# A change to a kernel

A Trainium2 kernel in raw Bass. Each change is traced through the code before it is run; then its result is given, and at the end why.

## The inputs

From the reference program:

~~~python
D_MODEL = 1024
BATCH = 1
SEQ = 512
DEPTH = 1
HEAD_DIM = 64
ATT_WIDTH = D_MODEL // 2
RWKV_WIDTH = D_MODEL - ATT_WIDTH
ATT_HEADS = ATT_WIDTH // HEAD_DIM
RWKV_HEADS = RWKV_WIDTH // HEAD_DIM
MIX_WIDTH = ATT_WIDTH + RWKV_WIDTH
DILATED_PATTERNS = ((128, 1), (512, 4), (2048, 16))
DECAY_LORA = 64
AAA_LORA = 64
GATE_LORA = 128
SHIFT_WIDTH = 3 * RWKV_WIDTH + DECAY_LORA + AAA_LORA + GATE_LORA
IN_WIDTH = 3 * ATT_WIDTH + SHIFT_WIDTH
PEER_N_KEYS = 128
PEER_N_EXPERTS = PEER_N_KEYS * PEER_N_KEYS
PEER_HEADS = 8
PEER_KEY_DIM = 256
PEER_TOPK = 16
PEER_TOKEN_BLOCK = 128
NORM_EPS = 1e-6
LNX_EPS = 64e-5
MASK_VALUE = -1e30
RET_W = 3 * D_MODEL // 8
RET_HEADS = RET_W // HEAD_DIM
HGRN_W = 3 * D_MODEL // 8
HGRN_HEADS = HGRN_W // HEAD_DIM
HGRN_DK = HEAD_DIM
GLA_W = D_MODEL // 4
GLA_HEADS = GLA_W // HEAD_DIM
GLA_DK = HEAD_DIM // 2
GLA_QK = GLA_HEADS * GLA_DK
GLA_GATE_RANK = 16
GLA_TAU = 16.0
D_MIX = RET_W + HGRN_W + GLA_W
CHUNK = 64
ROPE_BASE = 10000.0
def setup_inputs(seed=0):
    out = dict(first_inputs(seed))
    for name, value in second_inputs(seed + 1).items():
        if name != "x":
            out[name + "_2"] = value
    return out
def setup_inputs(seed=0):
    import zlib
    import numpy as np
    out = dict(_drawn_inputs(seed))
    spreads = {}
    factors = {'norm1_g': 4.017,
     'q_norm_g': 8.0,
     'k_norm_g': 8.0,
     'w_decay_up': 6.894,
     'k_k': 3.93,
     'k_a': 3.237,
     'lnx_g': 8.0,
     'lnx_b': 8.0,
     'norm2_g': 8.0,
     'peer_w_query': 3.061,
     'peer_sub_keys1': 3.006,
     'peer_sub_keys2': 3.229,
     'peer_u': 3.38,
     'peer_v': 3.004,
     'norm_mix_2': 5.812,
     'norm_ffn_2': 6.405,
     'ret_norm_2': 8.0,
     'hgrn_norm_2': 8.0,
     'gla_ba_2': 8.0,
     'gla_norm_2': 8.0,
     'router_group_b_2': 8.0,
     'router_expert_b_2': 34.868,
     'norm_final_2': 8.861}
    for name, (base, spread) in spreads.items():
        noise = np.random.default_rng([zlib.crc32(name.encode()), seed]).standard_normal(out[name].shape)
        drawn = base * np.exp(spread * noise) if base else spread * noise
        out[name] = jnp.asarray(drawn.astype(out[name].dtype))
    for name, factor in factors.items():
        out[name] = (out[name] * factor).astype(out[name].dtype)
    return out
~~~

## The kernel

This version passes the check below. Parts that the changes do not touch are left out, as marked.

~~~python
from contextlib import ExitStack
import math
import numpy as np
import concourse.bass as bass
from concourse import mybir
ALU = mybir.AluOpType
ACT = mybir.ActivationFunctionType
AX = mybir.AxisListType
F32 = mybir.dt.float32
F32R = mybir.dt.float32r
I32 = mybir.dt.int32
U32 = mybir.dt.uint32
P = 128
S = 512
TT = S // P
D = 1024
KD = D // P
HD = 64
NEG_LOG_DECAY = math.exp(-0.5)
N_KEYS, PEER_HEADS, TOPK = 128, 8, 16
HK = PEER_HEADS * TOPK
N_EXPERTS, N_GROUPS, PER_GROUP, D_EXPERT = 32, 4, 8, 256
NR = N_GROUPS + N_EXPERTS
MOE_T = 64
MOE_EXTRA = 16
MOE_PAIRS = (N_EXPERTS + MOE_EXTRA) // 2
MOE_PLAIN = N_EXPERTS - MOE_EXTRA
# ... lines 28 to 45 left out
RC = 64
# ... lines 47 to 100 left out
class Core:
    def __init__(self, nc, dram, ctx):
        self.nc, self.dram, self.ctx = nc, dram, ctx
        self.names = {}
        self.retired, self.cleared = [], []
        self.bank = [ctx.enter_context(nc.psum_tensor(f"bank{i}", [P, S], F32)) for i in range(8)]
    def sb(self, name, shape, dt=F32, ctx=None, side=None):
        n = self.names[name] = self.names.get(name, 0) + 1
        name = name if n == 1 else f"{name}_{n}"
        return (ctx or self.ctx).enter_context(self.nc.sbuf_tensor(name, shape, dt, side=side))
    def sems(self, ctx, *names):
        held = ExitStack()
        found = []
        for name in names:
            n = self.names[name] = self.names.get(name, 0) + 1
            found.append(held.enter_context(self.nc.semaphore(name if n == 1 else f"{name}_{n}")))
        ctx.callback(self.retire, found, held)
        return found if len(found) > 1 else found[0]
# ... lines 119 to 135 left out
        at = VEC_AT[name][0]
# ... lines 137 to 152 left out
        self.core, self.items, self.issued = core, items, 0
# ... lines 154 to 171 left out
def repeat(ap, n):
    return ap.unsqueeze(2).to_broadcast([ap.shape[0], ap.shape[1], n])
def tiled(ap, n):
    return ap.unsqueeze(1).to_broadcast([ap.shape[0], n, ap.shape[1]])
def allocate(core):
    nc = core.nc
    core.x = core.sb("x", [P, KD, S])
    core.vec = core.sb("vec", [P, NVEC])
    core.ident = core.sb("ident", [P, P])
    core.ones = core.sb("ones", [P, P])
    core.headones = core.sb("headones", [P, P])
    core.mod = core.sb("mod", [P, 12 * KD])
    core.gain = core.sb("gain", [P, 4 * KD])
    core.root = core.sb("root", [P, S])
    core.h_rows = nc.dram_tensor("h_rows_kept", (S, D), F32, kind="Internal").ap()
    core.x_kept = nc.dram_tensor("x_kept", (P, KD * S), F32, kind="Internal").ap()
    core.cond_kept = nc.dram_tensor("cond_kept", (1, D), F32, kind="Internal").ap()
    core.answered = nc.dram_tensor("answered", (2 * S, D), F32, kind="Internal").ap()
# ... lines 190 to 198 left out
class Modulation:
    FIRST, NEEDED, QUARTERS = 28, 16, 64
    def __init__(self, core, st):
        self.core, self.at, self.conds = core, {}, [None, core.sb("cond_2", [P, D], ctx=st)[:, :]]
        self.dotted, self.added = core.sems(st, "mod_dotted", "mod_added")
        self.parts_added, self.next = 0, 0
    def lend(self, st, first, last, slots):
        loaded = [self.core.sems(st, f"mod_loaded{i}") for i in range(len(slots))]
        for n in range(first, last):
            i, turn = (n - first) % len(slots), (n - first) // len(slots)
            self.at[n] = slots[i], loaded[i], 16 * (turn + 1), n - len(slots) if turn else None
# ... lines 210 to 230 left out
        core = self.core
        dve.wait_ge(self.dotted, hi)
        at = VEC_AT["ada_b"][0]
# ... lines 234 to 242 left out
class LaterModulation:
    FIRST, LAST, PLACES = 64, 96, 3
    AT = [14 + 13 * j // 8 for j in range(32)]
    def __init__(self, core, st):
        self.core, self.made = core, 0
        flat_x = core.x[:, :, :].rearrange("p k t -> p (k t)")
        self.x, self.rows, self.cond = flat_x, [flat_x[:, i * D:i * D + D] for i in range(self.PLACES)], flat_x[:, self.PLACES * D:(self.PLACES + 1) * D]
        self.kept, self.back, self.cond_loaded, self.dotted, self.added = core.sems(st, "x_kept", "x_back", "cond_loaded", "later_dotted", "later_added")
        self.loaded = core.sems(st, *[f"later_loaded{i}" for i in range(self.PLACES)])
        self.rejoined = core.sems(st, "rows_rejoined")
# ... lines 253 to 255 left out
    def begin(self, sp, scaled):
        sp.wait_ge(self.kept, 16)
        sp.wait_ge(scaled, KD)
        sp.dma_start(self.cond, self.core.cond_kept.rearrange("a n -> (a n)").partition_broadcast(P)).then_inc(self.cond_loaded, 16)
# ... lines 260 to 287 left out
        core, lo, hi = self.core, self.FIRST, self.LAST
        at = VEC_AT["ada_b"][0]
# ... lines 290 to 294 left out
def stage_first(core, zr, qk, v, h, m, bias, bias_loaded):
    nc, ring, x, bank = core.nc, core.ring, core.x, core.bank
# ... lines 297 to 311 left out
    with ExitStack() as st:
# ... lines 313 to 325 left out
        in_loaded, c_loaded, c2_loaded, c_squashed, squared, summed, logged, inverted, scaled, shifted = core.sems(
            st, "in_loaded", "c_loaded", "c2_loaded", "c_squashed", "squared", "norm_summed", "logged", "inverted", "norm_scaled", "shifted")
        x_loaded, w_first = core.sems(st, "x_loaded0", "x_loaded1"), core.sems(st, "w_first0", "w_first1")
        r_upper, r_split, w_upper, w_split, chunk_used, bank_full = core.sems(
            st, "r_upper", "r_split", "w_upper", "w_split", "chunk_used", "bank_full")
        stay_ready, gains_ready, copied, stayed, left, emptied = core.sems(
            st, "stay_ready", "gains_ready", "qk_copied", "stayed", "left", "z_emptied")
        q_squared, q_summed, q_logged, q_inverted, q_normed = core.sems(
            st, "q_squared", "q_summed", "q_logged", "q_inverted", "q_normed")
        with nc.Block() as block:
            @block.sync
            def _(sp):
                core.clear_used(sp)
                first_half, last_half = slice(0, HALF), slice(HALF, KD)
# ... lines 340 to 344 left out
                def weights(part, sems):
                    for i in range(2):
                        src = ring.items[i].rearrange("(k p) n -> p k n", p=P)
                        sp.dma_start(ring.view(i)[:, part, :], src[:, part, :]).then_inc(sems[i], 16)
# ... lines 349 to 376 left out
            def _(pe):
# ... lines 378 to 382 left out
                for c, (i, k) in enumerate(CHUNKS):
                    kind, _, tiles = PLAN[i]
                    if k == 0 and i >= 2:
                        pe.wait_ge(copied, n_of("qk", i - 1))
# ... lines 387 to 394 left out
                    for f in range(tiles):
                        mine = slice(f * P, f * P + P)
                        for j, (w, r) in enumerate(((w_lo, r_hi), (w_hi, r_lo), (w_hi, r_hi))):
                            a, b = (r[:, k, mine], w[:, c % CH, :]) if kind == "v" else (w[:, c % CH, mine], r[:, k, :])
# ... lines 399 to 403 left out
                    if c in SUM_AT:
# ... lines 405 to 408 left out
                        else:
                            pe.wait_ge(copied, 4)
                        pe.matmul(sum_bank[j % 2][:, :], core.headones[:, :], sq(j), start=True, stop=True).then_inc(q_summed, 1)
            @block.scalar
            def _(act):
                for to, name in ((core.ident, "ident"), (core.ones, "ones"), (core.headones, "headones")):
                    act.dma_start(to[:, :], core.dram[name]).then_inc(in_loaded, 16)
                def row(k):
                    act.wait_ge(scaled, k + 1)
                    act.activation(h[:, k, :], h[:, k, :], ACT.Identity, bias=shift[:, k:k + 1]).then_inc(shifted, 1)
                    act.wait_ge(shifted, k + 1)
                    act.activation(r_hi[:, k, :], h[:, k, :], ACT.Copy).then_inc(r_upper, 1)
                def upper(c):
# ... lines 422 to 429 left out
                    act.activation(w_hi[:, c % CH, 0:w.shape[2]], w[:, k, :], ACT.Copy).then_inc(w_upper, 1)
                def copy_qk(j):
                    act.wait_ge(chunk_used, FIRST_TWO - 1 + j // 4)
                    act.activation(qk[:, j, :], tile_bank(j // 4, j % 4)[:, :], ACT.Copy).then_inc(copied, 1)
                def square_qk(j):
                    act.wait_ge(copied, j + 1)
                    act.activation(sq(j), qk[:, j, :], ACT.Square).then_inc(q_squared, 1)
                def evacuate(i):
# ... lines 438 to 445 left out
                    for f in range(tiles):
                        act.activation(zr[:, at + f, :], tile_bank(i, f)[:, :], ACT.Copy, scale=stay[:, at + f:at + f + 1]).then_inc(stayed, 1)
# ... lines 448 to 477 left out
                for f in (0, 2):
                    act.wait_ge(bank_full, f + 1)
                    act.activation(v[:, f, :], tile_bank(ITEMS - 1, f)[:, :], ACT.Copy)
            @block.vector
            def _(dve):
                def scale(k):
                    dve.scalar_tensor_tensor(out=h[:, k, :], in0=x[:, k, :], scalar=gain[:, k:k + 1], in1=rms[:, :],
                                             op0=ALU.mult, op1=ALU.mult).then_inc(scaled, 1)
# ... lines 486 to 563 left out
def stage_project(core, first, plan, rhs, only_dve=False, norm=None, root=None, router=None, ahead=None, later=None, rest=None):
# ... lines 565 to 572 left out
    with ExitStack() as st:
        r_hi, r_lo = [core.sb(n, [P, KD, S], F32R, ctx=st) for n in ("rhs_hi", "rhs_lo")]
        w_hi, w_lo = [core.sb(n, [P, CH, S], F32R, ctx=st) for n in ("w_hi", "w_lo")]
        r_upper, r_split, w_upper, w_split, chunk_used, act_emptied, dve_emptied = core.sems(
            st, "r_upper", "r_split", "w_upper", "w_split", "chunk_used", "act_emptied", "dve_emptied")
        low_summed, high_summed = core.sems(st, "low_rows_summed", "high_rows_summed")
        bank_full, scaled, shifted, squared, summed, logged = core.sems(st, "bank_full", "norm_scaled", "shifted", "squared", "norm_summed", "logged")
# ... lines 580 to 582 left out
        def evacuate(eng, i, mine, emptied):
            if i < len(items) - 1:
                eng.wait_ge(chunk_used, (i + 1) * KD)
            for f, rows, width, evac in items[i][1]:
                if mine(f):
# ... lines 588 to 590 left out
        def by_chunk(eng, split, mine, emptied):
            for i in range(len(items)):
                for k in range(KD):
                    if k == CH and i >= 1:
                        evacuate(eng, i - 1, mine, emptied)
                    split(i, k)
            evacuate(eng, len(items) - 1, mine, emptied)
        with nc.Block() as block:
            @block.sync
            def _(sp):
# ... lines 601 to 607 left out
                if rest is not None:
                    rest.begin(sp, scaled)
# ... lines 610 to 618 left out
            def _(act):
                def upper(i, k):
# ... lines 621 to 625 left out
                    act.activation(w_hi[:, c % CH, 0:w.shape[2]], w[:, k, :], ACT.Copy).then_inc(w_upper, 1)
                def row(k):
                    if norm is not None:
                        act.wait_ge(scaled, k + 1)
                        act.activation(rhs[:, k, :], rhs[:, k, :], ACT.Identity, bias=norm[1][:, k:k + 1]).then_inc(shifted, 1)
                        act.wait_ge(shifted, k + 1)
                    act.activation(r_hi[:, k, :], rhs[:, k, :], ACT.Copy).then_inc(r_upper, 1)
# ... lines 633 to 665 left out
            def _(dve):
# ... lines 667 to 674 left out
                def split(i, k):
                    if norm is not None and i == 0:
                        for n in range(0 if k == 0 else k + ROWS - 1, min(k + ROWS, KD)):
                            dve.scalar_tensor_tensor(out=rhs[:, n, :], in0=core.x[:, n, :], scalar=norm[0][:, n:n + 1], in1=core.root[:, :],
                                                     op0=ALU.mult, op1=ALU.mult).then_inc(scaled, 1)
# ... lines 680 to 745 left out
                    pe.wait_ge(dve_emptied, n_dve[0])
                    pe.wait_ge(low_summed, 3)
                    pe.matmul(core.bank[0][:, :], core.ones[:, :], rhs[:, 0, :], start=True, stop=False)
                    pe.wait_ge(high_summed, 3)
                    pe.matmul(core.bank[0][:, :], core.ones[:, :], rhs[:, 4, :], start=False, stop=True).then_inc(summed, 1)
                if router is not None:
                    router.score(pe, rhs, dve_emptied, sum(n_dve))
def copy_to(dest):
    def evac(eng, psum, f):
        d = dest(f)
        if eng.engine == mybir.EngineType.Activation:
            return eng.activation(d, psum, ACT.Copy)
        return eng.tensor_copy(d, psum)
    return evac
BIASES = 3
def attention_bias(core, st):
    lent = core.ring.slots[:, 1:3, :].rearrange("p r n -> p (r n)")
    return ([lent[:, j * TT * S:(j + 1) * TT * S].rearrange("p (i t) -> p i t", i=TT) for j in range(BIASES)],
            core.sems(st, *[f"bias_loaded{j}" for j in range(BIASES)]))
def stage_attention(core, qk, v, att, m, bias, bias_loaded):
    nc, bank = core.nc, core.bank
    HEADS, SCORES = 8, 4
    GROUPS = [(p, i) for p in range(HEADS // 2) for i in range(TT)]
    UNITS = [(2 * p + h, i) for p, i in GROUPS for h in range(2)]
# ... lines 770 to 784 stand in the diff
                core.clear_used(sp)
                sp.dma_start(core.cond_kept, m.conds[1][0:1, :]).then_inc(cond_kept, 16)
                for h in range(BIASES, HEADS):
                    earlier = h - BIASES
                    sp.wait_ge(biased, PAIR * (earlier // 2) + PAIR - 1 + earlier % 2)
                    sp.dma_start(bias[h % BIASES], core.dram["att_bias"][h, :, :, :]).then_inc(bias_loaded[h % BIASES], 16)
                for j in range(BIASES):
                    sp.wait_ge(bias_loaded[j], 16 * len(range(j, HEADS, BIASES)))
                sp.wait_ge(cond_kept, 16)
            @block.tensor
            def _(pe):
                def scores(g):
                    p, i = GROUPS[g]
                    if g >= 2:
                        pe.wait_ge(biased, 2 * g - 2)
                    for h, part in ((0, 0), (1, 1), (0, 1), (1, 0)):
                        at = i * P + part * HD
                        mm = pe.matmul(score_bank(2 * g + h)[half_rows(part), :], qk[half_rows(h), p, at:at + HD], qk[half_rows(h), 4 + p, :],
                                       start=True, stop=True)
                    mm.then_inc(scored, 1)
                def turn(u):
                    pe.wait_ge(raised, u + 1)
                    if u >= 2:
                        pe.wait_ge(copied, u - 1)
# ... lines 809 to 855 stand in the diff
                    if u >= SCORES:
                        dve.wait_ge(turned, u - SCORES + 1)
                    dve.tensor_tensor(score[:, u % SCORES, :], score_bank(u)[:, :], bias[h % BIASES][:, i, :], ALU.add).then_inc(biased, 1)
# ... lines 859 to 889 stand in the diff
    for name, n in VEC_COLS:
        flat = a[name].reshape(-1)
        if name in ("q_norm_g", "k_norm_g"):
            flat = np.tile(flat, 2)
        cols.append(flat.reshape(n, P).T)
    rows = lambda name: a[name][0]
    dram = {"vec": np.concatenate(cols, 1), "xT": a["x"][0].T, "positions": a["positions_2"]}
    halves = [rows(src).T.reshape(-1, 2, P, D).transpose(0, 2, 1, 3).reshape(-1, P, 2 * D) for src in ("ada_w", "w_ada_2")]
    dram["ada_rows"] = np.concatenate(halves)
    dram["c_rows"] = np.stack([a["c"].reshape(-1), a["c_2"].reshape(-1)])
    for name, src in (("w_in", "w_in"), ("w_in2", "w_in_2"), ("w_out", "w_out"),
                      ("w_out2", "w_out_2"), ("w_query", "peer_w_query"), ("g_up", "g_up"), ("wa2", "gla_wa2_2")):
        dram[name] = rows(src)
    gate_up = np.concatenate([rows("expert_w_gate_2"), rows("expert_w_up_2")], 2)
    experts = np.concatenate([w.reshape(N_EXPERTS, -1, P, w.shape[2]).transpose(0, 2, 1, 3).reshape(N_EXPERTS * P, -1)
                              for w in (gate_up, rows("expert_w_down_2"))], 1)
    for u in range(MOE_UNITS):
        dram[f"experts{u}"] = experts[:, u * MOE_UNIT:(u + 1) * MOE_UNIT]
    dram["decay_up"] = np.concatenate(list(rows("w_decay_up")), 1)
    dram["a_up"] = np.concatenate(list(rows("a_gate_up")), 1)
    dram["keys"] = np.concatenate([rows("peer_sub_keys1").T, rows("peer_sub_keys2").T], 1)
    dram["uv"] = np.concatenate([rows("peer_u"), rows("peer_v")], 1)
    dram["router_w"] = np.concatenate([rows("router_group_w_2"), rows("router_expert_w_2")], 1)
# ... lines 913 to 915 left out
def build(nc, dram, out):
    with ExitStack() as ctx:
        core = Core(nc, dram, ctx)
# ... lines 919 to 925 left out
        core.ring = WeightRing(core, [in1[i] for i in IN1_ORDER] + cuts(dram["w_out"], [512] * 2)
                               + cuts(dram["w_query"], [512] * 4) + [in2[i] for i in IN2_ORDER] + [None]
                               + cuts(dram["w_out2"], [512] * 2))
        allocate(core)
        mixed = core.sb("mixed", [P, KD, S])
        first_block(core, 0, mixed)
        second_block(core, 13, mixed, out)
        core.give_back()
def first_block(core, first, mixed):
    with ExitStack() as held:
        m = Modulation(core, held)
        with ExitStack() as st:
            zr = core.sb("zr", [P, 14, S], ctx=st)
            with ExitStack() as s2:
# ... lines 940 to 942 left out
                stage_first(core, zr, qk, v, mixed, m, bias, bias_loaded)
                stage_attention(core, qk, v, mixed, m, bias, bias_loaded)
            stage_rwkv(core, zr, mixed, m)
        stage_residual(core, first + 7, mixed, core.mod[:, 16:24], later=m)
    stage_peer(core, first + 9, mixed)
def stage_rwkv(core, zr, mixed, m):
    nc = core.nc
    R, K, V = 0, 4, 8
    with ExitStack() as st:
# ... lines 952 to 956 left out
        stage_rwkv_scan(core, zr, sig, a, kk, sel, restart, mixed, m)
def stage_rwkv_scan(core, zr, sig, a, kk, sel, restart, mixed, m):
    nc, bank = core.nc, core.bank
    R, K, V = 0, 4, 8
    ROUNDS, NC, NL = 8, S // RC, len(RLEVELS)
    PAIRS = ROUNDS // 2
    lam = NEG_LOG_DECAY
    UNITS, OPENING = 2 * ROUNDS, 6
    M_FIRST, M_LAST = m.FIRST, m.QUARTERS // 2
    units_of_level = lambda l: range(8 + 2 * l, min(10 + 2 * l, UNITS))
    with ExitStack() as st:
# ... lines 968 to 993 left out
        (lora_loaded, restart_loaded, squashed, halved, unit_full, unit_raised, fixed, made, kk_squared, kk_full, clamped, kk_logged,
         inverted, kk_scaled, sel_made, x_reloaded) = core.sems(
# ... lines 996 to 1001 left out
        (g_loaded, gate_raised, gate_squashed, centre_made, cols_made, y_centred, squared, sq_summed, logged, rooted, rated, bonus_scaled,
         keyed, weighed, b_summed, b_copied, bonused, normed, added, g_full, g_copied) = core.sems(
            st, "g_loaded", "gate_raised", "gate_squashed", "centre_made", "cols_made", "y_centred", "squared", "sq_summed", "var_logged",
            "rooted", "rated", "bonus_scaled", "keyed", "weighed", "b_summed", "b_copied", "bonused", "normed", "added", "g_full", "g_copied")
        (tables, eyes, summed, raised, ops_dve, ops_pool, turned, turn_out, grams, gram_out, xs_full, xs_out, z_full, z_out, w_full, w_out,
         end_full, end_out, gain_out, u_full, u_out, s_full, state_out, held_out, y_full, y_copied, y_added) = core.sems(
# ... lines 1008 to 1014 left out
        half_rows = lambda j: slice(HD * j, HD * j + HD)
        units = lambda ap: ap.rearrange("p (u t) -> p u t", t=RC)
        chunk = lambda ap, c, h: ap[half_rows(h), c * RC:c * RC + RC]
# ... lines 1018 to 1041 left out
        with nc.Block() as block:
            @block.sync
            def _(sp):
# ... lines 1045 to 1054 left out
                sp.wait_ge(unit_raised, UNITS)
# ... lines 1056 to 1065 left out
            def _(dve):
                def prelude(n, part):
# ... lines 1068 to 1075 left out
                    elif part == 1:
                        dve.wait_ge(summed, at + 2)
                        dve.scalar_tensor_tensor(out=units(e1), in0=repeat(total[:, :], RC), scalar=-0.5, in1=units(e1),
# ... lines 1079 to 1090 left out
                    elif part == 3:
                        dve.wait_ge(raised, 4 * n + 1)
                        dve.wait_ge(kk_scaled, f + 1)
                        dve.scalar_tensor_tensor(out=alpha, in0=kk[:, f, :], scalar=-1.0, in1=p_prev, op0=ALU.mult, op1=ALU.mult).then_inc(ops_dve, 1)
                    elif part == 4:
                        dve.wait_ge(ops_pool, 2 * n + 1)
                        dve.wait_ge(raised, 4 * n + 3)
# ... lines 1098 to 1111 left out
                def level(n, l, h):
# ... lines 1113 to 1119 left out
                    one = columns(mask_of(n, 2 + l), m, early).unsqueeze(1).to_broadcast([P, TT, RC // (2 * m), m])
                    dve.tensor_tensor(to, ps, one, ALU.mult).then_inc(z_out, 1)
                def chain(n, hs):
# ... lines 1123 to 1126 left out
                    mine = slice(c * RC, c * RC + RC)
                    here = gain[:, mine]
# ... lines 1129 to 1138 left out
                    else:
                        dve.wait_ge(u_full, 7 * n + k)
                        dve.tensor_tensor(u_sb[:, mine], U_BANK[:, 0:HD], y0[:, mine], ALU.add).then_inc(u_out, 1)
# ... lines 1142 to 1145 left out
                def gains(n):
                    dve.wait_ge(end_full, 3 * n + 3)
                    dve.wait_ge(raised, 4 * n + 4)
                    part = slice(1, NC) if rev_of(n) else slice(0, NC - 1)
                    dve.tensor_tensor(units(gain)[:, part, :], units(bank[END_BANK[2]][:, :])[:, part, :], repeat(step[:, n % 2, 0:NC - 1], HD),
                                      ALU.mult).then_inc(gain_out, 1)
                def add_y(n):
                    if n >= 0 and rev_of(n):
                        y = mixed[:, 4 + pair_of(n), :]
# ... lines 1155 to 1157 left out
                def columns_of_output():
                    dve.scalar_tensor_tensor(out=centre[:, :], in0=core.headones[:, :], scalar=-1.0 / HD, in1=core.ident[:, :],
# ... lines 1160 to 1260 left out
                dve.tensor_tensor(mixed[:, 4 + last, :], gate[last], rstd[last], ALU.mult)
            @block.gpsimd
            def _(pool):
# ... lines 1264 to 1270 left out
                def reads(n):
                    pool.wait_ge(raised, 4 * n + 2)
# ... lines 1273 to 1300 left out
                for f in range(PAIRS - 1):
                    pool.wait_ge(added, f + 1)
                    pool.wait_ge(g_copied, f + 1)
                    pool.tensor_tensor(mixed[:, 4 + f, :], gate[f], rstd[f], ALU.mult)
            @block.scalar
            def _(act):
                def decays(n, part):
                    at, prev, sign = (e2, e1, lam) if rev_of(n) else (e1, e2, -lam)
                    if part == 0:
                        act.wait_ge(summed, 7 * n + 4)
                        act.activation(p_prev, prev, ACT.Exp, scale=sign).then_inc(raised, 1)
                        if n >= 1:
                            act.wait_ge(ops_pool, 2 * n)
                        act.activation(p_at, at, ACT.Exp, scale=sign).then_inc(raised, 1)
                    else:
                        act.activation(p_inv, at, ACT.Exp, scale=-sign).then_inc(raised, 1)
                        act.wait_ge(summed, 7 * n + 5)
                        act.activation(step[:, n % 2, 0:NC - 1], step[:, n % 2, 0:NC - 1], ACT.Exp, scale=-0.5 * lam).then_inc(raised, 1)
                def copy_y(n):
                    if n >= 0 and not rev_of(n):
                        act.wait_ge(y_full, n + 1)
                        act.activation(mixed[:, 4 + pair_of(n), :], Y_BANK[:, :], ACT.Copy).then_inc(y_copied, 1)
# ... lines 1323 to 1341 left out
                act.activation(low[HD:P, :], zr[HD:P, 12, :], ACT.Copy).then_inc(squashed, 1)
# ... lines 1343 to 1358 left out
                for n in range(ROUNDS):
                    early, late = early_late(n)
                    for j in turns_of(n):
                        to = (vN[pair_of(n) % 2], alphaN, betaN[n % 2], kappaN)[j]
                        act.wait_ge(turned, turn_no(n, j))
                        act.activation(to, bank[TURN_BANK[j]][:, :], ACT.Copy).then_inc(turn_out, 1)
# ... lines 1365 to 1368 left out
                    act.activation(xs, bank[7][:, :], ACT.Copy).then_inc(xs_out, 1)
                    for l, m in enumerate(RLEVELS):
                        for h in range(2):
                            whole = slice(h * 4 * RC, (h + 1) * 4 * RC)
                            act.wait_ge(w_full, 2 * NL * n + 2 * l + h + 1)
                            if l == 0:
                                act.activation(inv[:, whole], w_bank[h][:, 0:4 * RC], ACT.Copy).then_inc(w_out, 1)
                                act.activation(invT[:, whole], w_bank[h][:, 4 * RC:8 * RC], ACT.Copy).then_inc(w_out, 1)
                            else:
                                if l < NL - 1:
                                    act.activation(columns(inv[:, whole], m, early), compact(w_bank[h][:, 0:2 * RC], m), ACT.Copy).then_inc(w_out, 1)
                                act.activation(columns(invT[:, whole], m, late), compact(w_bank[h][:, 4 * RC:6 * RC], m), ACT.Copy).then_inc(w_out, 1)
# ... lines 1381 to 1391 left out
                    for j, to in enumerate((ahat, y0)):
                        act.wait_ge(end_full, 3 * n + j + 1)
                        act.activation(to, bank[END_BANK[j]][:, :], ACT.Copy).then_inc(end_out, 1)
                act.activation(core.root[:, 0:1], core.ones[:, 0:1], ACT.Ln)
                for what, f in SIDE:
# ... lines 1397 to 1404 left out
                    elif what == "bonus":
                        act.wait_ge(b_summed, f + 1)
                        act.activation(bonus[f], side_bank((what, f))[:, :], ACT.Copy).then_inc(b_copied, 1)
                    else:
                        act.wait_ge(g_full, f + 1)
                        act.activation(gate[f], side_bank((what, f))[:, :], ACT.Copy).then_inc(g_copied, 1)
# ... lines 1411 to 1414 left out
            def _(pe):
                def turn(n, j):
                    f = pair_of(n)
                    src = (zr[:, V + f, :], alpha, beta, kappa)[j]
                    if j >= 1:
                        pe.wait_ge(ops_dve, 3 * n + j)
                    if n >= 1:
                        if j == 2:
                            pe.wait_ge(end_out, 2 * n)
                        elif j == 3:
                            pe.wait_ge(gain_out, n)
                    for c in range(NC):
                        for h in range(2):
                            mm = pe.matmul(chunk(bank[TURN_BANK[j]], c, h), chunk(src, c, h), core.ident[half_rows(h), half_rows(h)], start=True, stop=True)
                    mm.then_inc(turned, 1)
                def gram(n, g):
# ... lines 1431 to 1433 left out
                    if g - 1 in turns_of(n):
                        pe.wait_ge(turn_out, turn_no(n, g - 1))
# ... lines 1436 to 1439 left out
                def xs_products(n):
                    pe.wait_ge(turn_out, turn_no(n, 3))
# ... lines 1442 to 1446 left out
                def part_product(out, lhs, rhs, m, half, q):
                    for i in range(TT):
                        c = q * TT + i
                        for h in range(2):
                            if half is None:
                                mm = pe.matmul(chunk(out, i, h), chunk(lhs, c, h), chunk(rhs, c, h), start=True, stop=True)
                            else:
                                mm = pe.matmul(compact(out[half_rows(h), i * RC // 2:(i + 1) * RC // 2], m), chunk(lhs, c, h),
# ... lines 1455 to 1554 left out
                for n in range(ROUNDS):
# ... lines 1556 to 1581 left out
                    if n == 0:
                        pe.wait_ge(unit_raised, UNITS)
# ... lines 1584 to 1587 left out
                def side(i):
                    what, f = SIDE[i]
                    if what == "centre":
# ... lines 1591 to 1595 left out
                        pe.matmul(C_BANK[f][:, :], centre[:, :], mixed[:, 4 + f, :], start=True, stop=True).then_inc(y_centred, 1)
# ... lines 1597 to 1623 left out
                pe.matmul(C_BANK[last][:, :], centre[:, :], mixed[:, 4 + last, :], start=True, stop=True).then_inc(y_centred, 1)
                sum_squares(last, S3_BANK)
def stage_residual(core, first, src, gate, router=None, later=None):
# ... lines 1627 to 1634 left out
class TopKeys:
    LOWEST = -3.0e38
    PARTS = 16
    def __init__(self, core, st, sc, idx, gates, scratch, iota):
        self.sc, self.idx, self.gates, self.iota = sc, idx, gates, iota
        self.step, self.gate, self.near_ready, self.near_raised, self.head_ready = core.sems(
# ... lines 1641 to 1649 left out
        self.at = core.sb("topk_at", [P, 2, TOPK], U32, ctx=st)
        self.pos = core.sb("topk_pos", [P, TOPK], U32, ctx=st)
        self.part = core.sb("topk_part", [P, 2, TOPK], U32, ctx=st)
        self.den = core.sb("gate_den", [P, 1], ctx=st)
    def part_of_head(self, dve, g, part):
        t, h = divmod(g, PEER_HEADS)
        mine = slice(h * TOPK, h * TOPK + TOPK)
# ... lines 1657 to 1735 left out
        elif part == 15:
# ... lines 1737 to 1741 left out
            dve.tensor_copy(self.idx[:, t, mine], self.expert).then_inc(self.head_ready, 1)
            dve.tensor_scalar(self.gates[:, t, mine], self.near, self.den[:, :], None, ALU.mult).then_inc(self.head_ready, 1)
    def raised(self, act, g):
# ... lines 1745 to 1756 left out
def stage_peer(core, first, mixed):
    nc, bank, x, ring = core.nc, core.bank, core.x, core.ring
# ... lines 1759 to 1762 left out
    HEADS = TT * PEER_HEADS
    N = TT * HK
# ... lines 1765 to 1776 left out
    scored = lambda g: at_unit[("s0", g // 2, 0)] if g < PEER_HEADS else at_unit[("s3", 2 * (g % PEER_HEADS) + 1, 0)]
    slot_of = lambda n: n % OWN if n < SWITCH else (n - SWITCH) % (OWN + LENT)
    users = [[n for n in range(N) if slot_of(n) == j] for j in range(OWN + LENT)]
    earlier = {n: mine[i - 1] if i else None for mine in users for i, n in enumerate(mine)}
    landed = {n: 16 * (i + 1) for mine in users for i, n in enumerate(mine)}
    with ExitStack() as st:
# ... lines 1783 to 1800 left out
        (keys_loaded, iota_loaded, pool_gate, scaled, shifted, slot_free, dotted, gelued, weighed, diagonal, y_copied, y_turned, x_added, bank_full,
         act_emptied, squared, summed, rooted, gelu_loaded, row_turned, row_copied) = core.sems(st, *names)
# ... lines 1803 to 1827 left out
        with nc.Block() as block:
# ... lines 1829 to 1837 left out
            def _(pool):
# ... lines 1839 to 1849 left out
                pool.wait_ge(pool_gate, N)
            @block.vector
            def _(dve):
# ... lines 1853 to 1862 left out
                for ts in stretches:
                    for k in range(KD):
                        dve.scalar_tensor_tensor(out=h2[:, k, ts], in0=x[:, k, ts], scalar=gain[:, k:k + 1], in1=core.root[:, ts],
                                                 op0=ALU.mult, op1=ALU.mult).then_inc(scaled, 1)
                dve.wait_ge(iota_loaded, 16)
                for g in range(AHEAD):
                    dve.wait_ge(act_emptied, scored(g) + 1)
                    for part in range(topk.PARTS):
                        topk.part_of_head(dve, g, part)
                for n in range(N):
                    (t, column), j = divmod(n, HK), n % DEPTH
                    if column == 0 and t == 1:
                        dve.wait_ge(act_emptied, at_unit[("turn", 1, 1)] + 1)
# ... lines 1876 to 1884 left out
                    if g < HEADS:
                        if n % TOPK == 0:
                            dve.wait_ge(act_emptied, scored(g) + 1)
# ... lines 1888 to 1895 left out
            def _(act):
                def copy_block(t):
# ... lines 1898 to 1900 left out
                    for half in range(2):
                        act.activation(y[:, half * S:half * S + S], bank[2 * (t % 2) + half][:, :], ACT.Copy).then_inc(y_copied, 1)
# ... lines 1903 to 1911 left out
                def copy_rows(t, g):
                    act.wait_ge(row_turned, 2 * (t - 2) + g + 1)
                    act.activation(hN[:, t % 2, g * S:g * S + S], bank[7][:, :], ACT.Copy).then_inc(row_copied, 1)
                def copy_unit(u):
# ... lines 1916 to 1918 left out
                    act.activation(dest(u), shaped(u), ACT.Copy).then_inc(act_emptied, 1)
                for i, ts in enumerate(stretches):
                    for k in range(KD):
                        act.wait_ge(scaled, i * KD + k + 1)
# ... lines 1923 to 1931 left out
                for n in range(N):
# ... lines 1933 to 1946 left out
                    act.activation(diag[:, j, :], core.ident[:, :], ACT.Identity, scale=weight[:, j:j + 1]).then_inc(diagonal, 1)
# ... lines 1948 to 1965 left out
            def _(pe):
# ... lines 1967 to 2020 left out
                def turn(u):
                    _, i, g = units[u]
                    pe.wait_ge(shifted, KD * (2 if i else 1))
                    for j in range(4):
                        mm = pe.transpose(unit_bank(u)[:, j * P:j * P + P], h2[:, 4 * g + j, i * P:i * P + P], core.ident[:, :])
                    return mm
# ... lines 2027 to 2079 left out
        stage_project(core, first, plan, mixed, norm=(core.gain[:, 16:24], core.mod[:, 48:56]), ahead=ahead, rest=rest)
# ... lines 2081 to 2088 left out
class MixerAhead:
# ... lines 2090 to 2100 left out
    def __init__(self, core, st, zt, zg, mixed):
        self.core, self.zt, self.zg = core, zt, zg
# ... lines 2103 to 2108 left out
        self.turned = [mixed[:, i, :] for i in range(6)]
        self.keys = zg[:, 3:6, :]
        (self.angles_loaded, self.wa_loaded, self.rot_loaded, self.restart_loaded, self.step_sem, self.lb_shift, self.lb_raised, self.sig_done, self.floored,
         self.u_full, self.u_biased, self.u_abs, self.u_logged, self.q_raised, self.reduced, self.turned_angle, self.logged, self.low_logged,
         self.sine_done, self.cosine_done, self.rot_full, self.rot_added) = core.sems(
# ... lines 2114 to 2130 left out
        core, zg, keys, logs, low, u = self.core, self.zg, self.keys, self.logs, self.low, self.u
# ... lines 2132 to 2164 left out
    def on_vector(self, dve, c, r_split, emptied_by):
        core, zg, zt, keys, logs, low, u, lb = self.core, self.zg, self.zt, self.keys, self.logs, self.low, self.u, self.lb
# ... lines 2167 to 2228 left out
        if 48 <= c < 51 or 54 <= c < 57:
# ... lines 2230 to 2233 left out
            dve.tensor_tensor(self.turned[i], zt[:, i, :], sin, ALU.mult).then_inc(self.sine_done, 1)
# ... lines 2235 to 2247 left out
    def on_tensor(self, pe, c, act_emptied, n_act):
        bank = self.core.bank
# ... lines 2250 to 2255 left out
        for i in range(6):
            if c == self.ROT_AT[i]:
# ... lines 2258 to 2262 left out
                pe.matmul(bank[self.ROT_BANK[i]][:, :], self.rot[:, :], self.turned[i], start=True, stop=True).then_inc(self.rot_full, 1)
def flat(ap):
    return ap.rearrange("p a t -> p (a t)")
def stage_mixer(core, zt, zg, v, mixed, lent, ahead, first, gate_tiles, rest):
    nc, bank = core.nc, core.bank
    NC, NL = S // RC, len(MIX_LEVELS)
    GATED, GLA, RET, UNITS = 3, 3, 4, 7
# ... lines 2270 to 2272 left out
    turn_bank = lambda g, n: bank[6] if g < GLA else bank[4 + n] if g < RET else bank[3]
# ... lines 2274 to 2277 left out
    with ExitStack() as st:
# ... lines 2279 to 2306 left out
        SCORES = 7 * GATED + 14
# ... lines 2308 to 2313 left out
        half_rows = lambda j: slice(HD * j, HD * j + HD)
# ... lines 2315 to 2323 left out
        with nc.Block() as block:
# ... lines 2325 to 2349 left out
            def _(act):
# ... lines 2351 to 2403 left out
                for r in range(3):
                    spread = act.activation(by_column(dec[r]), tiled(ret_total[:, r, :], HD), ACT.Copy)
# ... lines 2406 to 2527 left out
                def scale(j):
                    row = mixed[:, ROWS[j], :]
                    name, i = GAINS[j]
                    dve.wait_ge(rms_raised, j + 1)
                    dve.wait_ge(gated, j + 1)
                    dve.scalar_tensor_tensor(out=row, in0=row, scalar=core.col(name, i), in1=sq[j], op0=ALU.mult, op1=ALU.mult).then_inc(scaled, 1)
# ... lines 2534 to 2716 left out
        self.core = core
        new = lambda name: core.ctx.enter_context(core.nc.semaphore(name))
        (self.loaded, self.zeroed, self.weighed, self.row_summed, self.square_summed, self.scored, self.scored_copied) = [
            new(name) for name in ("router_loaded", "router_zeroed", "router_weighed", "row_summed", "square_summed", "logits_scored", "scored_copied")]
        self.w_arrived = [new(f"expert_arrived{s}") for s in range(MOE_SLOTS)]
    def experts_semaphores(self):
        core = self.core
# ... lines 2724 to 2737 left out
        self.stored = [new(f"tile_stored{s}") for s in range(MOE_RING)]
# ... lines 2739 to 2741 left out
        core = self.core
# ... lines 2743 to 2752 left out
        self.earlier = core.sb("earlier", [P, P], ctx=st)
        self.table = core.sb("dispatch", [P, N_EXPERTS + MOE_EXTRA + P + MOE_PAIRS + 2 * TT + 1], ctx=st)
        self.to_jump = core.sb("to_jump", [P, N_EXPERTS], ctx=st)
        self.scores = core.sb("router_scores", [P, S], ctx=st)
# ... lines 2757 to 2822 left out
def pair_order():
    plain, mixed = MOE_PLAIN // 2, MOE_EXTRA
# ... lines 2825 to 2838 left out
def stage_experts(core, router, out, buf):
    nc, bank, T, N = core.nc, core.bank, MOE_T, MOE_PAIRS
    r = router
    iota, earlier, table = r.iota, r.earlier, r.table
# ... lines 2843 to 2852 left out
    with ExitStack() as st:
# ... lines 2854 to 2871 left out
        at = core.sb("expert_at", [P, TT, 8], U32, ctx=st)
# ... lines 2873 to 2911 left out
        turned = lambda half: turned_bank[half][:, :].rearrange("p (k t) -> p k t", t=P)
        hidden = hid_bank[:, 0:NF * P].rearrange("p (f t) -> p f t", t=P)
        mine = lambda half: slice(half * T, half * T + T)
# ... lines 2915 to 2917 left out
        with nc.Block() as block:
# ... lines 2919 to 2991 left out
            def _(pe):
# ... lines 2993 to 3024 left out
                def turn(n, half):
                    if half == 0:
                        pe.wait_ge(r.t_arrived[n % MOE_RING], 16 * (n // MOE_RING + 1))
                    if n >= 1:
                        pe.wait_ge(r.tok_copied, 2 * (n - 1) + half + 1)
                    for k in range(HALF):
                        at = (half * HALF + k) * P
                        mm = pe.transpose(turned_bank[half][:, k * P:(k + 1) * P], tokens[:, n % MOE_RING, at:at + P], core.ident[:, :])
                    mm.then_inc(r.tile_turned, 1)
# ... lines 3034 to 3272 left out
                def scale(i):
                    dve.wait_ge(r.x_rooted, i + 1)
                    dve.reciprocal(rms[:, i, :], rms[:, i, :]).then_inc(r.x_inverted, 1)
                    dve.wait_ge(r.x_inverted, i + 1)
                    dve.wait_ge(r.x_gained, KD * (i + 1))
                    dve.tensor_tensor(buf[:, :, block_of(i)], buf[:, :, block_of(i)], tiled(rms[:, i, :], KD), ALU.mult).then_inc(r.x_scaled, 1)
# ... lines 3279 to 3298 left out
~~~

## The check

Each version is built for the chip and then run in the instruction-level simulator with its race detector on. The run must end, and the outputs must be finite and agree with the reference within bounds. A version can fail by a data race, a semaphore race, a deadlock, NaN or inf, wrong values, a read of memory that it has not written, or a refusal by the build. The simulator fills memory that was never written with NaN and refuses most reads of bytes that still belong to an earlier tile. The race detector takes semaphore waits and drains, with what follows from them, as order. Queue order serves between TensorE's matmuls and transposes, except in the row-tile case below; on another engine it does not order a compute instruction's write after an earlier compute instruction's read, whatever the distance. It also counts as data races, when nothing orders them, two engines on one PSUM bank and 32-partition quadrant, reads included; two matmuls from different row tiles of one tiling mode into one bank and quadrant; and two Pool instructions in which different Q7 cores both read or both write the same 16 partitions, the cores being counted from each operand's start partition. A wait on an engine's compute instruction covers its earlier compute instructions. Most reads of SBUF or PSUM bytes last written under another tensor's name are refused, padding included.

## Change 1, to the kernel above

~~~diff
--- before.py
+++ after.py
@@ -770,15 +770,16 @@
     N, PAIR = len(UNITS), 2 * TT
     with ExitStack() as st:
         score = core.sb("score", [P, SCORES, S], ctx=st)
-        probT = core.sb("probT", [P, 2, TT, P], ctx=st)
-        out_rows = core.sb("att_rows", [P, 2, PAIR, HD], ctx=st)
+        probT = core.sb("probT", [P, SCORES, TT, P], ctx=st)
         top = core.sb("top", [P, N], ctx=st)
         den = core.sb("den", [P, N], ctx=st)
-        scored, biased, topped, raised, turned, copied, mixed, inverse, scaled, out_turned, stored, cond_kept = core.sems(
-            st, "scored", "biased", "topped", "raised", "turned", "copied", "att_mixed", "inverse", "scaled", "out_turned", "stored", "cond_kept")
+        scored, biased, topped, raised, turned, copied, mixed, inverse, scaled, spread, stored, cond_kept = core.sems(
+            st, "scored", "biased", "topped", "raised", "turned", "copied", "att_mixed", "inverse", "scaled", "inverse_spread", "stored", "cond_kept")
         half_rows = lambda h: slice(HD * h, HD * h + HD)
         score_bank = lambda u: bank[u % SCORES]
         turn_bank = lambda u: bank[4 + u % 2]
+        out_bank = lambda n: bank[6 + n % 2]
+        att_of = lambda n: att[:, n // 2, n % 2 * 2 * P:(n % 2 + 1) * 2 * P]
         with nc.Block() as block:
             @block.sync
             def _(sp):
@@ -809,47 +810,49 @@
                     for j in range(TT):
                         mm = pe.transpose(turn_bank(u)[:, j * P:j * P + P], score[:, u % SCORES, j * P:j * P + P], core.ident[:, :])
                     mm.then_inc(turned, 1)
-                def mix(u):
-                    h, i = UNITS[u]
-                    pe.wait_ge(copied, u + 1)
-                    if u % PAIR == 0 and u >= PAIR:
-                        pe.wait_ge(scaled, u // PAIR)
-                    at = u % PAIR * HD
+                def mix(g):
+                    p, i = GROUPS[g]
+                    pe.wait_ge(copied, 2 * g + 2)
+                    if g % 2 == 0 and g >= 4:
+                        pe.wait_ge(scaled, g // 2 - 1)
+                    at = g % 2 * P
                     for j in range(TT):
-                        mm = pe.matmul(bank[6][:, at:at + HD], probT[:, u % 2, j, :], v[:, j, h * HD:h * HD + HD], start=j == 0, stop=j == TT - 1)
+                        for h in range(2):
+                            mine = slice((2 * p + h) * HD, (2 * p + h) * HD + HD)
+                            mm = pe.matmul(out_bank(g // 2)[half_rows(h), at:at + P], v[:, j, mine], probT[:, (2 * g + h) % SCORES, j, :],
+                                           start=j == 0, stop=j == TT - 1)
                     mm.then_inc(mixed, 1)
-                def turn_out(p):
-                    pe.wait_ge(scaled, p + 1)
-                    if p >= 1:
-                        pe.wait_ge(stored, p)
-                    for i in range(TT):
-                        mm = pe.transpose(bank[7][:, i * P:i * P + P], out_rows[:, p % 2, 2 * i:2 * i + 2, :].rearrange("p h d -> p (h d)"), core.ident[:, :])
-                    mm.then_inc(out_turned, 1)
+                def spread_inverse(n):
+                    pe.wait_ge(inverse, n + 1)
+                    for g in (2 * n, 2 * n + 1):
+                        at = (2 + g % 2) * P
+                        for h in range(2):
+                            mm = pe.matmul(out_bank(n)[half_rows(h), at:at + P], den[:, 2 * g + h:2 * g + h + 1].to_broadcast([P, HD]), core.ident[:, :],
+                                           start=True, stop=True)
+                    mm.then_inc(spread, 1)
                 scores(0)
                 scores(1)
                 for g in range(len(GROUPS)):
-                    for h in range(2):
-                        u = 2 * g + h
-                        turn(u)
-                        if h == 0 and g + 2 < len(GROUPS):
-                            scores(g + 2)
-                        if u >= 2:
-                            mix(u - 2)
-                    if g % TT == 2 and g >= TT:
-                        turn_out(g // TT - 1)
-                mix(N - 2)
-                mix(N - 1)
-                turn_out(HEADS // 2 - 1)
+                    turn(2 * g)
+                    if g + 2 < len(GROUPS):
+                        scores(g + 2)
+                    turn(2 * g + 1)
+                    if g >= 1:
+                        mix(g - 1)
+                    if g % 2 == 0 and g >= 2:
+                        spread_inverse(g // 2 - 1)
+                mix(len(GROUPS) - 1)
+                spread_inverse(len(GROUPS) // 2 - 1)
             @block.vector
             def _(dve):
-                def scale(p):
-                    dve.wait_ge(mixed, PAIR * (p + 1))
-                    if p >= 2:
-                        dve.wait_ge(out_turned, p - 1)
-                    mine = den[:, p * PAIR:(p + 1) * PAIR]
+                def invert(n):
+                    dve.wait_ge(raised, 4 * n + 4)
+                    mine = den[:, 4 * n:4 * n + 4]
                     dve.reciprocal(mine, mine).then_inc(inverse, 1)
-                    dve.wait_ge(inverse, p + 1)
-                    dve.tensor_tensor(out_rows[:, p % 2, :, :], bank[6][:, :].rearrange("p (u d) -> p u d", d=HD), repeat(mine, HD), ALU.mult).then_inc(scaled, 1)
+                def scale(n):
+                    dve.wait_ge(stored, n + 1)
+                    mine = att_of(n)
+                    dve.tensor_tensor(mine, mine, out_bank(n)[:, 2 * P:4 * P], ALU.mult).then_inc(scaled, 1)
                 for u, (h, i) in enumerate(UNITS):
                     dve.wait_ge(scored, u // 2 + 1)
                     dve.wait_ge(bias_loaded[h % BIASES], 16 * (h // BIASES + 1))
@@ -859,31 +862,35 @@
                     if u >= 1:
                         dve.wait_ge(biased, u)
                         dve.tensor_reduce(top[:, u - 1:u], score[:, (u - 1) % SCORES, :], AX.X, ALU.max, negate=True).then_inc(topped, 1)
-                    if u % PAIR == 3 and u >= PAIR:
-                        scale(u // PAIR - 1)
+                    if u % 4 == 1 and u >= 4:
+                        invert(u // 4 - 1)
+                    if u % 4 == 3 and u >= 4:
+                        scale(u // 4 - 1)
                 dve.wait_ge(biased, N)
                 dve.tensor_reduce(top[:, N - 1:N], score[:, (N - 1) % SCORES, :], AX.X, ALU.max, negate=True).then_inc(topped, 1)
-                scale(HEADS // 2 - 1)
+                invert(N // 4 - 1)
+                scale(N // 4 - 1)
             @block.scalar
             def _(act):
                 def copy_turned(u):
                     act.wait_ge(turned, u + 1)
-                    if u >= 2:
-                        act.wait_ge(mixed, u - 1)
-                    act.activation(probT[:, u % 2, :, :], turn_bank(u)[:, :].rearrange("p (j t) -> p j t", j=TT), ACT.Copy).then_inc(copied, 1)
-                def store(p):
-                    act.wait_ge(out_turned, p + 1)
-                    act.activation(att[:, p, :], bank[7][:, :], ACT.Copy).then_inc(stored, 1)
+                    if u >= SCORES:
+                        act.wait_ge(mixed, u // 2 - 1)
+                    act.activation(probT[:, u % SCORES, :, :], turn_bank(u)[:, :].rearrange("p (j t) -> p j t", j=TT), ACT.Copy).then_inc(copied, 1)
+                def store(n):
+                    act.wait_ge(mixed, 2 * n + 2)
+                    act.wait_ge(spread, n + 1)
+                    act.activation(att_of(n), out_bank(n)[:, 0:2 * P], ACT.Copy).then_inc(stored, 1)
                 for u in range(N):
                     act.wait_ge(topped, u + 1)
                     act.activation(score[:, u % SCORES, :], score[:, u % SCORES, :], ACT.Exp, bias=top[:, u:u + 1],
                                    accum_out=den[:, u:u + 1]).then_inc(raised, 1)
                     if u >= 1:
                         copy_turned(u - 1)
-                    if u % PAIR == 6 and u >= PAIR:
-                        store(u // PAIR - 1)
+                    if u % 4 == 2 and u >= 4:
+                        store(u // 4 - 1)
                 copy_turned(N - 1)
-                store(HEADS // 2 - 1)
+                store(N // 4 - 1)
 def inputs_to_dram(inputs):
     a = {k: np.asarray(v) for k, v in inputs.items()}
     cols = []
~~~

### Trace

1. Hunks in order.
   - Allocation: `probT` goes from 2 to `SCORES` = 4 slots. `out_rows` goes. Semaphore `out_turned` becomes `spread`. `out_bank(n)` is bank 6 or 7, and `att_of(n)` is a 256-column piece of `att`.
   - PE: `mix` goes per group, with `v` stationary and `probT` moving. `turn_out` goes. `spread_inverse` multiplies a broadcast `den` column by `core.ident`. The loop is re-ordered.
   - DVE: `invert(n)` and `scale(n)` replace `scale(p)`; the new scale works in place on `att`.
   - ACT: the `copy_turned` guard changes, and `store(n)` copies PSUM columns 0:256 to `att`.

2. Space. `probT` grows by 2·4·128·4 = 4096 bytes per partition; `out_rows` was 2·8·64·4 = 4096. The net is 0. The semaphore list has 12 names before and after.

3. Indices. N = 32 units, 16 groups, u = 2g+h, g = 4p+i.
   - n = 0 covers g = 0, 1 (p 0, i 0, 1), and `att_of(0)` is row 0, columns 0:256.
   - n = 3 covers g = 6, 7 (p 1, i 2, 3), and `att_of(3)` is row 1, columns 256:512.
   - n = 7 covers g = 14, 15, giving row 3, columns 256:512.
   - The old output put head h, depth d at partition 64h+d. The new one writes `half_rows(h)`, the same place.

4. Values of `mix`. The stationary operand `v[:, j, mine]` is [128 keys, 64], the moving operand `probT[..., j, :]` is [128 keys, 128 queries], and out is [64, 128]. `turn` puts the keys of block j on partitions and queries on columns, so the contraction is over keys. The slot `(2*g + h) % SCORES` equals u % 4, which `copy_turned` writes. The operand pair is the old pair swapped, so the dtype pairing is unchanged.

5. Do the interleaved accumulations clear each other's bits? Order is j=0 h=0 start, j=0 h=1 start, then j=1 h=0, and so on. The Trainium skill's PSUM page says a first matmul clears the 2 KiB bank only over the quadrants it writes. h=0 writes quadrants 0 and 1, h=1 writes 2 and 3, so h=1's start leaves h=0's bits set. Group 2n+1 starts after group 2n stopped; its start clears bits but keeps data. `spread_inverse(n)` also starts in this bank, so it has to stay outside an open group of either mix. At g = 2 the loop issues `mix(1)` and then `spread_inverse(0)`; at the tail `mix(15)` precedes `spread_inverse(7)`. No open group is cut.

6. Row tiles: both `mix` and `spread_inverse` contract over 128 partitions, so the two column halves share one full row tile. The row-split `scores` matmuls write banks 0 to 3 only. Nothing from different row tiles meets in banks 6 and 7.

7. Values of `spread_inverse`. out[m, t] = Σ_k den[k]·ident[k, t] = den[t] on all 64 rows of the half. Is a zero-step stationary legal? Dim 0 still steps partitions, and the free dim has step 0 and count 64, which fits a step/count pair. `to_broadcast` expands a size-1 dim here as it does in `repeat`. Both operands are F32 in SBUF, out is fp32 in PSUM, and 128 columns at 256 or 384 fit the bank. The other products are finite times zero. Both halves and both column blocks get written, so `out_bank(n)[:, 2*P:4*P]` is covered fully.

8. Order of `den`. ACT writes column u with `raised`. `invert(n)` waits for 4n+4, so columns 4n..4n+3 are complete: n=0 needs 4, n=7 needs 32. PE waits for `inverse` n+1 before reading columns 2·2n..2·(2n+1)+1, exactly the same four. No other column is touched by these reads.

9. `probT` reuse. u = 4 waits for `mixed` 1: `mix(0)` has read slots 0 and 1. u = 6 waits for 2, slots 2 and 3. u = 31 waits for 14: `mix(13)` read units 26, 27, slots 2 and 3, and unit 31 goes to slot 3. `mix(g)` waits for `copied` 2g+2, covering both units. The turn banks keep `copied` u-1.

10. Banks 6 and 7 between engines. Could ACT read while PE writes? `store(n)` waits for `mixed` 2n+2 and `spread` n+1, PE's last writes there. DVE's `scale(n)` waits for `stored` n+1, hence the ACT read is over and the PE writes precede it transitively. The next PE writer of the bank is `mix(2n+4)`: g = 4 waits for `scaled` 1, g = 14 for `scaled` 6, which is `scale(5)` on bank 7. Odd g follows its even partner on PE. No two engines meet in a bank.

11. `att` in place. ACT's write is seen by DVE through `stored`. DVE takes one SBUF and one PSUM input, and input and output are the same pattern. No later ACT store touches the same 256 columns.

12. Removed waits. The old DVE wait on `inverse` protected `repeat(mine, HD)`; DVE no longer reads `den` after inverting, and that wait now stands on PE. The old `out_turned` and `stored` waits guarded `out_rows` and bank 7's transpose, both gone. The `score` slot rewrite still waits for `turned` u-3, which implies raised and topped for unit u-4.

13. Deadlock, first trip. DVE at u = 5 needs `raised` 4; topped 4 was issued at u = 4. At u = 7, DVE issues bias(7) and topped 7 before `scale(0)`, which waits for `stored` 1. ACT at u = 6 needs topped 7, then `copy_turned(5)` needs turned 6 and mixed 1, then `store(0)` needs mixed 2 and spread 1. PE at g = 2 needs raised 5 and 6, biased 6 for `scores(4)`, copied 4, inverse 1: all issued by DVE by u = 6. It completes.

14. Middle and last. PE g = 7 runs `mix(6)`, needing `scaled` 2; `scale(1)` sits at DVE u = 11, which needs `store(1)` at ACT u = 10 and `spread_inverse(1)` at g = 4. At u = 31 DVE issues topped 31, then `scale(6)` needs `stored` 7: ACT u = 30 needs turned 30 and spread 7, both from PE g = 14, whose needs end at raised 30 and inverse 7 (u = 29). Then topped 32, `invert(7)` with raised 32, PE's turn(31), `mix(15)`, `spread_inverse(7)`, `store(7)`, `scale(7)`. ACT's `copy_turned(31)` precedes `store(7)` and needs turned 32 and mixed 14. No cycle appears, and each count reaches its last wait (mixed 16, spread 8, stored 8).

15. Weighing: no fault has been followed to failure. The riskiest new access is the shared bank of `out_bank(n)`, passing PE to ACT to DVE and back; `pe.wait_ge(scaled, g // 2 - 1)` closes the return, and the quadrant-wise clear keeps the two interleaved heads apart. The residual risk is a builder rule on the zero-step stationary operand. The forecast is a pass.

Verdict before the run: it passes the check (chance of passing: 90 in 100).

### Result

The version passed the check.

## Why change 1 passed

A near version failed with a data race:

~~~text
PsumBankConflict: PSUM bank conflict (core 0): Activation READ(bank6) and the earlier PE WRITE(bank6) both use PSUM bank 6, partitions 0-31, and nothing orders them: the earlier instruction is PE instruction #703 and engine Activation is only synchronized with PE instructions through #700.
Prior Instruction I-1625 :  PE Matmult out=[dt.float32@bank6_set+384:[[512, 64], [1, 128]]] in=[dt.float32@ident_set:[[128, 128], [1, 128]], dt.float32@den_set+2:[[32, 128], [0, 64]]] start_tensor_calc=True stop_tensor_calc=True tile_size=(128, 64) tile_position=(0, 0) 
[cut]
~~~

From that version to this one:

~~~diff
--- before.py
+++ after.py
@@ -852,5 +852,4 @@
                 def scale(n):
                     dve.wait_ge(stored, n + 1)
-                    dve.wait_ge(spread, n + 1)
                     mine = att_of(n)
                     dve.tensor_tensor(mine, mine, out_bank(n)[:, 2 * P:4 * P], ALU.mult).then_inc(scaled, 1)
@@ -881,4 +880,5 @@
                 def store(n):
                     act.wait_ge(mixed, 2 * n + 2)
+                    act.wait_ge(spread, n + 1)
                     act.activation(att_of(n), out_bank(n)[:, 0:2 * P], ACT.Copy).then_inc(stored, 1)
                 for u in range(N):
~~~

The easiest place to break was the shared bank of `out_bank(n)`. PE fills columns 0:256 in `mix` and 256:512 in `spread_inverse(n)`, while `store(n)` reads only `out_bank(n)[:, 0:2 * P]`. The columns are disjoint, but the check's rule and the Trainium skill's PSUM page both count bank and 32-partition quadrant, not address.

In the passing version `store(n)` waits for `mixed` 2n+2 and then for `act.wait_ge(spread, n + 1)`. All PE writes to the bank are therefore over before ACT reads it. `scale(n)` waits for `stored` n+1, which carries the same order to DVE. PE returns to the bank in `mix(2n+4)` only after `scaled` n+1.

The near version had the `spread` wait in `scale`, not in `store`. Its message names PE instruction #703, writing `bank6_set+384` with stationary `den_set+2`. That fits `spread_inverse(0)` at g = 1, h = 0: column 384 is (2 + 1)·128. ACT was synchronized only through #700, likely the last matmul of `mix(1)`. The reading instruction is not printed in full; `store(0)` is the likely one, being the only ACT code that reads banks 6 and 7 in this stage.

The trace in hindsight. Step 10 decided it: `store(n)` waits for both `mixed` and `spread`, and the way back goes through `scaled`.

One phrase is false. Step 13 says of raised 5 and 6, biased 6, copied 4 and inverse 1 that they are "all issued by DVE by u = 6". `raised` and `copied` are ACT's increments; DVE issues only `biased` 6 and `inverse` 1, both at u = 5, and the `topped` that ACT needs. The absence of a cycle still holds.

The pass settles step 15's doubt about the zero-step stationary operand for this build and simulator. Behaviour on a chip was not run.

To carry over. When a change places two PE products in different columns of one PSUM bank and quadrant, check that the first reader on another engine waits for the later product too, or that the later product waits for that reader, because the hazard goes by bank and quadrant, not by columns.
